# A change to a kernel

A Trainium2 kernel in raw Bass. Each change is traced through the code before it is run; then its result is given, and at the end why.

## The inputs

From the reference program:

~~~python
D_MODEL = 1024
BATCH = 1
SEQ = 512
DEPTH = 1
HEAD_DIM = 64
BRANCH_W = D_MODEL // 4
N_BRANCH = 4
N_HEADS = BRANCH_W // HEAD_DIM
SC_K = 3
SB_BLOCK = 128
SSM_GROUPS = 2
SSM_STATE = 64
SSM_CONV_K = 4
SSM_CHUNK = 256
SSM_CONV_DIM = BRANCH_W + 2 * SSM_GROUPS * SSM_STATE
MOBA_BLOCK = 256
MOBA_TOPK = 3
MOBA_QCHUNK = 128
SEQ_MULTIPLE = 256
FFN_HIDDEN = ((8 * D_MODEL + 3 * 256 - 1) // (3 * 256)) * 256
RMS_EPS = 1e-6
W_A_IN = 3 * BRANCH_W
W_B_IN = 3 * BRANCH_W
W_C_IN = BRANCH_W + SSM_CONV_DIM + N_HEADS
W_D_IN = 3 * BRANCH_W
W_G_IN = N_BRANCH * D_MODEL
IN_SPLITS = [W_A_IN, W_A_IN + W_B_IN, W_A_IN + W_B_IN + W_C_IN,
             W_A_IN + W_B_IN + W_C_IN + W_D_IN]
N_IN = W_A_IN + W_B_IN + W_C_IN + W_D_IN + W_G_IN
CHUNK = 64
EPS = 1e-6
ATT_HEADS = 16
ATT_KV_HEADS = 2
ATT_GROUP = ATT_HEADS // ATT_KV_HEADS
ATT_WIDTH = ATT_HEADS * HEAD_DIM
KV_WIDTH = ATT_KV_HEADS * HEAD_DIM
WINDOW = 128
WINDOW_CHUNKS = WINDOW // CHUNK
ROPE_THETA = 500000.0
def setup_inputs(seed=0):
    out = dict(first_inputs(seed))
    for name, value in second_inputs(seed + 1).items():
        if name != "x":
            out[name + "_2"] = value
    return out
def setup_inputs(seed=0):
    import zlib
    import numpy as np
    out = dict(_drawn_inputs(seed))
    spreads = {}
    factors = {'ssm_conv_b': 4.486,
     'ssm_norm_g': 6.155,
     'norm2_g': 4.616,
     'final_g': 2.75,
     'norm_g_2': 3.039,
     'b_merge_2': 24.563,
     'att_sinks_2': 64.0,
     'sg_b_2': 2.889,
     'sg_ln_g_2': 8.0,
     'sg_ln_b_2': 28.96}
    for name, (base, spread) in spreads.items():
        noise = np.random.default_rng([zlib.crc32(name.encode()), seed]).standard_normal(out[name].shape)
        drawn = base * np.exp(spread * noise) if base else spread * noise
        out[name] = __import__('jax').numpy.asarray(drawn.astype(out[name].dtype))
    for name, factor in factors.items():
        out[name] = (out[name] * factor).astype(out[name].dtype)
    return out
~~~

## The kernel

This version passes the check below. Parts that the changes do not touch are left out, as marked.

~~~python
import numpy as np
import concourse.bass as bass
from concourse import mybir
from contextlib import ExitStack
SEQ, DM = 512, 1024
P = 128
KD = DM // P
TT = SEQ // P
HEADS, DH = 4, 64
BW = HEADS * DH
FFN = 2816
FT = FFN // P
# ... lines 13 to 28 left out
for _n, _w in (("g1", 8), ("ca", 6), ("cw", 16), ("cb", 4), ("ng", 2), ("dsk", 2), ("g2", 8), ("fg", 8),
               ("ng2", 8), ("bm", 16), ("fg2", 8), ("sink", 16), ("dtb", 4), ("alog", 4),
# ... lines 31 to 40 left out
def build_program(nc, x, par, cst1, cst2a, w_in, w_branch, w_o, w_gu, w_down, w_in2, sg_w, sg_b, ln_g,
# ... lines 42 to 46 left out
    ctx = ExitStack()
    with ctx:
        base = (nc.sbuf_base + 31) // 32 * 32
        def place(name, shape, kb, dt=f32):
            return nc.alloc_sbuf_tensor_at(name, shape, dt, offset=base + int(kb * KB))
        sems = {}
        def sem(name):
            if name not in sems:
                sems[name] = ctx.enter_context(nc.semaphore(name))
            return sems[name]
# ... lines 57 to 69 left out
        Z0 = 116.0
# ... lines 71 to 112 left out
        msq = place("msq", [P, 2, SEQ], Z0 + 28)
        mrs = place("mrs", [P, 2, SEQ], Z0 + 24)
        acc0 = place("acc0", [P, SEQ], Z0)
        sq0 = place("sq0", [P, 2, SEQ], Z0 + 2)
        ah = place("ah", [P, 8, SEQ], Z0, f32r)
        al = place("al", [P, 8, SEQ], Z0 + 16, f32r)
        fg_t = place("fg_t", [P, 2, SEQ], Z0 + 64)
        fu_t = place("fu_t", [P, 2, SEQ], Z0 + 68)
        acc1 = place("acc1", [P, SEQ], Z0 + 32)
        acc2 = place("acc2", [P, SEQ], Z0 + 34)
        sq1 = place("sq1", [P, 2, SEQ], Z0 + 36)
        sq2 = place("sq2", [P, 2, SEQ], Z0 + 40)
        r1 = place("r1", [P, SEQ], Z0 + 44)
        r2 = place("r2", [P, SEQ], Z0 + 46)
        cs2 = place("cs2", [P, 2, SEQ], 48)
        lng = place("lng", [P, DM], 52)
        lnb = place("lnb", [P, DM], 56)
        ath = place("ath", [P, KD, SEQ], Z0, f32r)
        atl = place("atl", [P, KD, SEQ], Z0 + 16, f32r)
        sgh = place("sgh", [P, KD, SEQ], Z0, f32r)
        sgl = place("sgl", [P, KD, SEQ], Z0 + 16, f32r)
        vg = place("vg", [P, TT, DM], Z0 + 32)
# ... lines 135 to 140 stand in the diff
        za = place("za", [P, 4, SEQ], Z0 + 56)
        za_last = place("za_last", [P, 2, SEQ], Z0 + 28)
        k2 = place("k2", [P, 2, SEQ], Z0 + 64)
        v2 = place("v2", [P, TT, GW], Z0 + 68)
        wp = place("wp", [P, 3, 2, 256], Z0 + 70)
        wpt = place("wpt", [P, 2, SEQ], Z0 + 76)
        att_t = place("att_t", [P, SEQ], Z0 + 80)
        g2t = place("g2t", [P, 2, SEQ], Z0 + 64)
        ub = place("ub", [P, 2, SEQ], Z0 + 64)
        zb = place("zb", [P, 2, SEQ], Z0 + 68)
        sgt = place("sgt", [P, 2, SEQ], Z0 + 72)
        y2h = place("y2h", [P, KD, SEQ], Z0 + 32, f32r)
        y2l = place("y2l", [P, KD, SEQ], Z0 + 64, f32r)
        D0 = Z0 + 82.25
        bsb = place("bsb", [P, 8, P], D0 + 1.5)
        wT = place("wT", [P, 8, P], D0 + 5.5)
        sgw = place("sgw", [P, 8, P], Z0 + 70)
        g4t = place("g4t", [P, 2, SEQ], D0 + 1.5)
        acc3 = place("acc3", [P, SEQ], Z0)
        sq3 = place("sq3", [P, 2, SEQ], Z0 + 2)
        fo = place("fo", [P, 2, SEQ], Z0 + 8)
        ot = place("ot", [P, TT, DM], Z0 + 16)
# ... lines 163 to 173 left out
        def pcol(name, i, n=1):
            return prm[:, PAR[name][0] + i:PAR[name][0] + i + n]
        ss = sml[:, 0:4]
        rcol = sml[:, 4:8]
        dtv = sml[:, 8:24]
        dta = sml[:, 24:40]
        dts = sml[:, 40:56]
        dts2 = sml[:, 56:72]
        dtq = sml[:, 72:88]
        adt = sml[:, 88:104]
        acs = sml[:, 104:120]
        ealog = sml[:, 120:124]
        fgng = sml[:, 124:132]
        mmx = sml[:, 132:136]
        mnm = sml[:, 136:140]
        mls = sml[:, 140:144]
        mrl = sml[:, 144:148]
        wmx = sml[:, 148:154]
        wnm = sml[:, 154:160]
        wls = sml[:, 160:166]
        wes = sml[:, 166:172]
        bns = sml[:, 172:220]
        mv = sml[:, 220:228]
        lrs = sml[:, 228:232]
# ... lines 198 to 215 stand in the diff
            return za[:, m % 4, :] if m < 6 else za_last[:, m - 6, :]
        def as_f32(ap):
            return ap.bitcast(f32)
        def outer(row):
            return row.rearrange("p (c q) -> p c q", q=P)[:, 0::3, :]
        def halves(bank, row):
            return (outer(row), outer(bank[0:64, :])), (row[:, P:3 * P], bank[64:P, P:3 * P])
        def head_rows(h):
            return slice(64 * (h % 2), 64 * (h % 2) + 64)
        def array_halves(h, q, k):
            own, other = head_rows(h), head_rows(h + 1)
            return (q[own, h // 2, :], k[own, h // 2, :]), (qs[other, h // 2, :], ks[other, h // 2, :])
        def cols(w, c0, n, k0=0, k=KD):
            return w[k0 * P:(k0 + k) * P, bass.ds(c0, n)].rearrange("(k p) c -> p k c", p=P)
        N_A = 12
        ORDER = (0, 2, 3, 1)
        N_B = 16
        n_b0, n_c0 = N_A, N_A + N_B
        n_d0 = n_c0 + 4
        ffn_units = []
        _n, _h = n_d0, 0
        for part in FFN_PARTS:
            ffn_units.append((_n, part, _h))
            _n += part + 4
            _h += part
        n_e0 = _n
        n_qz = n_e0 + 1
        n_vs = n_qz + 8
        n_ga = n_vs + 4
        n_uz = n_ga + 8
        n_gs = n_uz + 8
        n_o2 = n_gs + 8
        N_UNITS = n_o2 + 4
        def tiles_before(n):
# ... lines 250 to 258 stand in the diff
            return 16 * sum(dmas(m) for m in range(n % 2, n + 1, 2))
        block = ctx.enter_context(nc.Block())
        @block.sync
        def _(sp):
            def load_x(q):
                sp.dma_start(xtm[:, :, q * 256:(q + 1) * 256],
                             x[:, q * 256:(q + 1) * 256].rearrange("(t p) c -> p t c", p=P)).then_inc(sem(f"x_in{q}"), 16)
            def load(n, src, dst=None):
                sp.dma_start(raw[:, n % 2] if dst is None else dst, src).then_inc(sem(f"raw_in{n % 2}"), 16)
            def slot_free(n):
                if n >= 2:
                    sp.wait_ge(sem("lo_done"), 2 * (n - 1))
            a_cols = (IN_XA, IN_BG, IN_CG, IN_X, IN_BC, IN_Z, IN_QD, IN_KD, IN_VD, IN_QB, IN_KB, IN_VB)
            sp.dma_start(ident, cst1[:, 0:P]).then_inc(sem("ident_in"), 16)
            load_x(0)
            sp.dma_start(raw[:, 0, :, 0:P], cols(w_in, IN_XA, P)).then_inc(sem("first_raw"), 16)
            for q in range(1, 4):
                load_x(q)
            load(0, cols(w_in, IN_XA + P, P), raw[:, 0, :, P:])
            for n, c in enumerate(a_cols):
                if n >= 1:
                    slot_free(n)
                    load(n, cols(w_in, c, UC))
                if n == 1:
                    sp.dma_start(c1[:, P:], cst1[:, P:]).then_inc(sem("c1_in"), 16)
                    sp.dma_start(wdt_in[:, :, :], cols(w_in, IN_DT, HEADS)).then_inc(sem("wdt_in"), 16)
            def stream(n0, count, sources):
                with sp.Fori(0, count // 2) as i:
                    for j in range(2):
                        u, slot = 2 * i + j, (n0 + j) % 2
                        parts = sources(u, slot)
                        for src, _ in parts:
                            sp.lower_val(src.offset * 4)
                        sp.wait_ge(sem("lo_done"), 2 * u + 2 * (n0 - 1))
                        for src, dst in parts:
                            sp.dma_start(dst, src).then_inc(sem(f"raw_in{slot}"), 16)
# ... lines 295 to 298 left out
            def swap_rows(q, k):
                for half, whole in ((qs, q), (ks, k)):
                    for to in (0, 64):
                        sp.dma_start(half[to:to + 64, :, :], whole[64 - to:P - to, :, :]).then_inc(sem("swapped"), 16)
            for q, br in enumerate(ORDER[:2]):
                for u in range(4):
# ... lines 305 to 308 left out
                    if n == n_b0 + 1:
                        sp.wait_ge(sem("yc_lo"), 2)
                        sp.wait_ge(sem("tile_free"), tiles_before(8))
                        swap_rows(qd, kd)
                    if n == n_b0 + 5:
                        sp.wait_ge(sem("mo_s"), HEADS)
                        sp.wait_ge(sem("tile_free"), tiles_before(11))
# ... lines 316 to 319 left out
            sp.wait_ge(sem("tile_done"), tiles_before(n_c0))
            sp.dma_start(cs2[:, :, :], cst2a.rearrange("p (a s) -> p a s", a=2)).then_inc(sem("c2_in"), 16)
            sp.dma_start(lng[:, :], ln_g.partition_broadcast(P)).then_inc(sem("c2_in"), 16)
            sp.dma_start(lnb[:, :], ln_b.partition_broadcast(P)).then_inc(sem("c2_in"), 16)
            sp.wait_ge(sem("m_lo"), KD)
            sp.dma_start(bsb[:, :, :].rearrange("p g i -> p (g i)"), sg_b.partition_broadcast(P)).then_inc(sem("c2_in"), 16)
# ... lines 326 to 329 left out
                stream(n0 + part, 4, both(tiles_of(w_down, 0, h0, half), tiles_of(w_down, 0, h0 + half, part - half, raw, half)))
            slot_free(n_e0)
            for k in (0, 4):
                load(n_e0, cols(w_in2, I2_K, UC, k, 4), raw[:, n_e0 % 2, k:k + 4])
            sp.wait_ge(sem("tile_done"), tiles_before(n_e0))
            sp.dma_start(sgw[:, :, :], sg_w.rearrange("g i j -> i g j")).then_inc(sem("sgw_in"), 16)
            def stream_pairs(n0, first, second):
                with sp.Fori(0, 4) as p:
                    for j, (w, c0) in enumerate((first, second)):
                        slot = (n0 + j) % 2
                        src = cols(w, p * UC + c0, UC)
                        sp.lower_val(src.offset * 4)
                        sp.wait_ge(sem("lo_done"), 4 * p + 2 * (n0 + j - 1))
                        sp.dma_start(raw[:, slot], src).then_inc(sem(f"raw_in{slot}"), 16)
            def swap_rotary(p):
                sp.wait_ge(sem("tile_free"), tiles_before(n_qz + 2 * p) + 2)
                for r in (0, 64):
                    for a, b in ((0, 8), (8, 0)):
                        sp.dma_start(rope_t[r + a:r + a + 8, :, :], rope_s[r + b:r + b + 8, :, :]).then_inc(sem("rope_in"), 16)
            for p in range(4):
                for j, c0 in enumerate((I2_Q, I2_ZA)):
                    n = n_qz + 2 * p + j
# ... lines 352 to 365 stand in the diff
            swap_rotary(3)
            for u in range(1, 4):
                slot_free(n_vs + u)
                load(n_vs + u, cols(w_in2, I2_VS + u * UC, UC))
            stream_pairs(n_ga, (w_in2, I2_GA), (w_ao, 0))
            stream_pairs(n_uz, (w_in2, I2_U), (w_in2, I2_ZS))
            stream_pairs(n_gs, (w_in2, I2_GS), (w_so, 0))
            stream(n_o2, 4, both(tiles_of(w_o2, 0)))
            for half in range(2):
                for c in range(2):
                    for t in (2 * half, 2 * half + 1):
                        sp.wait_ge(sem("out_act" if t % 2 else "out_dve"), 2 * half + c + 1)
                        sp.dma_start(out[t * P:(t + 1) * P, c * 512:(c + 1) * 512], ot[:, t, c * 512:(c + 1) * 512])\
                            .then_inc(sem("o_out"), 16)
            sp.wait_ge(sem("o_out"), 128)
        @block.gpsimd
        def _(pool):
            def rest(n, s, with_b=False):
                pool.wait_ge(sem("hi_done"), n + 1)
                if with_b:
                    a = lambda t: t[:, s].rearrange("p k c -> p (k c)")
                    nc.gpsimd.tensor_tensor(a(wlo_b), a(raw_b), as_f32(a(whi_b)), ALU.subtract)
# ... lines 388 to 426 left out
        def _(pe):
            mm = nc.tensor.matmul
            def gemm_fm(T, n, s, xh, xl, kts, col, first, whi_=whi, wlo_=wlo, hooks=None, ready=None):
                bank = bank_of(T) if isinstance(T, int) else G[T[1]]
                Tv = T if isinstance(T, int) else T[0]
                if not isinstance(T, int) or T >= 4:
                    pe.wait_ge(sem("tile_free"), free_before(T) if isinstance(T, int) else Tv - 3)
# ... lines 434 to 454 left out
                pe.wait_ge(sem("tile_free"), free_before(T))
# ... lines 456 to 480 left out
                    pe.wait_ge(sem("tile_free"), free_before(tiles_before(n) + j))
# ... lines 482 to 500 left out
            def turn_in(m):
                pe.wait_ge(sem(f"x_in{m // 2}"), 16)
                for t in range(TT):
                    last = nc.tensor.transpose((G + M)[m][:, t * P:(t + 1) * P], xtm[:, t, m * P:(m + 1) * P], ident)
                last.then_inc(sem("xT_ps"), 1)
            def first_tile():
                bank = G[0]
# ... lines 508 to 597 left out
                    pe.wait_ge(sem("tile_free"), tiles_before(9))
# ... lines 599 to 616 left out
            def attend(bank, v, probs, h, done):
                for n, (a, w) in enumerate(REG):
                    vals = v[:, n, h * DH:(h + 1) * DH]
# ... lines 620 to 634 left out
                    pe.wait_ge(sem("tile_free"), tiles_before(12))
# ... lines 636 to 720 left out
            unit_last_k(n_e0, hh, hl, KD, ("h_lo", 2 * KD), sum_both, 1)
            def turn_rows():
# ... lines 723 to 729 left out
                last.then_inc(sem("wT_ps"), 1)
            def turn_keys():
                pe.wait_ge(sem("rcol_read"), 1)
                pe.wait_ge(sem("tile_free"), tiles_before(n_e0) + 2)
# ... lines 734 to 739 left out
            def w_scores(s):
# ... lines 741 to 743 left out
                if s == 0:
                    pe.wait_ge(sem("k_ready"), 1)
                if s == 1:
                    pe.wait_ge(sem("tile_free"), tiles_before(n_qz + 2))
                if s >= 2:
                    pe.wait_ge(sem("w_p"), s - 1)
                kv = m // 4
                for i in range(2):
# ... lines 752 to 754 left out
                    for h in range(2):
                        r = slice(64 * h, 64 * h + 64)
                        last = mm(w_bank(s)[64 * i:64 * i + 64, h, lo:192], q2[r, m % 4, n * 64:n * 64 + 64],
                                  k2[r, kv, k0 * 64:n * 64 + 64], start=True, stop=True)
                last.then_inc(sem("w_ps"), 1)
            def w_turn(s):
# ... lines 761 to 764 left out
                for h in range(2):
                    for kb_ in keys_of(c):
                        last = nc.tensor.transpose(M[2][:, (2 * h + kb_) * P:(2 * h + kb_ + 1) * P],
                                                   wp[:, s % 3, h, kb_ * P:(kb_ + 1) * P], ident)
                last.then_inc(sem("w_t"), 1)
            def w_values(s):
# ... lines 771 to 774 left out
                kv = m // 4
                for h in range(2):
                    for kb_ in keys_of(c):
                        last = mm(M[3][64 * h:64 * h + 64, c * P:(c + 1) * P], v2[:, c - 1 + kb_, kv * DH:(kv + 1) * DH],
# ... lines 779 to 793 left out
            for p in range(4):
                n = n_qz + 2 * p
# ... lines 796 to 811 left out
            unit_fm(n_ga, hooks={4: w_slot})
            unit_last_k(n_ga + 1, ath, atl, KD, ("at_lo", 0))
            pairs_after_first(n_ga, ath, atl)
            for p in range(4):
                unit_fm(n_uz + 2 * p)
                if p == 0:
                    pe.wait_ge(sem("vb_ready"), TT)
                    pe.wait_ge(sem("wT_copied"), 2)
                for j in range(2):
# ... lines 821 to 823 left out
                    for t in range(TT):
                        last = mm(M[m % 2][:, t * P:(t + 1) * P], vg[:, t, m * P:(m + 1) * P], wT[:, m, :],
# ... lines 826 to 838 left out
            def last_tile(m, half):
                T, n = LAST + 2 * half + m - 6, N_UNITS - 1
                o = G[T % 4][:, 0:HALF]
                tok, col = slice(half * HALF, (half + 1) * HALF), (m - 6) * P
                pe.wait_ge(sem("tile_free"), T - 3)
# ... lines 844 to 890 left out
        def _(act):
# ... lines 892 to 904 left out
            def link(ins):
                links[0] += 1
                ins.then_inc(sem("act_link"), 1)
                act.wait_ge(sem("act_link"), links[0])
            def rsqrt(dst, mean_of, n):
                link(fn(dst, mean_of, ACT.Ln, scale=1.0 / n, bias=pcol("eps", 0)))
# ... lines 911 to 916 left out
            for m in range(KD):
# ... lines 918 to 921 left out
                fn(hh[:, m, :], (G + M)[m][:, :], ACT.Copy, scale=pcol("g1", m)).then_inc(sem("h_hi"), 1)
# ... lines 923 to 934 left out
            fn(ealog, pcol("alog", 0, 4), ACT.Exp).then_inc(sem("ealog"), 1)
# ... lines 936 to 1023 left out
                            act.wait_ge(sem("tile_free"), tiles_before(5) + i - 3)
# ... lines 1025 to 1041 left out
                    act.wait_ge(sem("tile_free"), tiles_before(n) + 2 * j + 1)
# ... lines 1043 to 1048 left out
            for p in range(4):
                for j in range(2):
# ... lines 1051 to 1053 left out
                    act.wait_ge(sem("tile_free"), tiles_before(n_c0) + m + 1)
                    if m >= 2:
                        act.wait_ge(sem("acc0"), m - 1)
                    fn(hh[:, m, :], xT[:, m, :], ACT.Copy, scale=pcol("g2", m)).then_inc(sem("h_hi"), 1)
# ... lines 1058 to 1061 left out
            for f, (n0, part, h0) in enumerate(ffn_units):
# ... lines 1063 to 1066 left out
                        act.wait_ge(sem("tile_free"), 4 * i + tiles_before(n) + 1)
                        fn(fg_t[:, n % 2, :], fg_t[:, n % 2, :], ACT.Silu).then_inc(sem("gate_act"), 1)
                if f < len(FFN_PARTS) - 1:
                    with act.Fori(0, 2) as i:
                        for j in range(2):
                            split(n0 + part + j + 1, i)
                    continue
                for m in range(KD):
                    n = n0 + part + m // 2
                    if m % 2 == 0:
                        split(n + 1)
                    act.wait_ge(sem("tile_free"), tiles_before(n) + m % 2 + 1)
                    if m >= 2:
                        act.wait_ge(sem("acc2"), m - 1)
                    fn(hh[:, m, :], xT[:, m, :], ACT.Copy, scale=fgng[:, m:m + 1]).then_inc(sem("h_hi"), 1)
                    fn(sq1[:, m % 2, :], xT[:, m, :], ACT.Square)
                    fn(sq2[:, m % 2, :], xT[:, m, :], ACT.Square, scale=pcol("fg", m)).then_inc(sem("sq12"), 1)
            split(n_e0 + 1)
            act.preload_act_table_set(EXP_LN)
            act.wait_ge(sem("norm_ps"), 2)
            link(fn(r1[:, :], M[0][:, :], ACT.Ln, scale=1.0 / DM, bias=pcol("eps", 0)))
            fn(r2[:, :], r1[:, :], ACT.Exp, scale=-1.0).then_inc(sem("rms12"), 1)
            act.wait_ge(sem("rms12"), 1)
            fn(r1[:, :], r1[:, :], ACT.Exp, scale=-0.5).then_inc(sem("rms12"), 1)
# ... lines 1091 to 1096 stand in the diff
                b, m = 2 * (s % 3), s // TT
                for h in range(2):
                    p = w_bank(s)[:, h, w_from(s):]
                    fn(p, p, ACT.Exp, bias=wnm[:, b + h:b + h + 1], accum_out=wls[:, b + h:b + h + 1])
                for h in range(2):
                    last = fn(w_cols(s, 1)[:, h:h + 1], pcol("sink", 2 * m + h), ACT.Exp, bias=wnm[:, b + h:b + h + 1])
                last.then_inc(sem("w_e"), 1)
            def w_turned(s):
                act.wait_ge(sem("w_t"), s + 1)
                if s >= 2:
                    act.wait_ge(sem("w_v"), s - 1)
                if s % TT == 0:
                    for h in range(2):
                        last = fn(wpt[:, s % 2, (2 * h + 1) * P:(2 * h + 2) * P], M[2][:, (2 * h + 1) * P:(2 * h + 2) * P], ACT.Copy)
                else:
                    last = fn(wpt[:, s % 2, :], M[2][:, :], ACT.Copy)
                last.then_inc(sem("w_pt"), 1)
            def w_out(m):
                act.wait_ge(sem("w_o"), m + 1)
                fn(ath[:, m, :], att_t[:, :], ACT.Copy).then_inc(sem("at_hi"), 1)
            def w_slot():
                i = pos[0]
# ... lines 1119 to 1127 left out
            def attention_gate(m):
                act.wait_ge(sem("tile_free"), tiles_before(n_qz + m // 2 * 2 + 1) + m % 2 + 1)
# ... lines 1130 to 1132 left out
            for p in range(4):
                n = n_qz + 2 * p
# ... lines 1135 to 1150 left out
            split(n_ga + 1)
# ... lines 1152 to 1154 left out
                act.wait_ge(sem("tile_free"), tiles_before(n_vs + 4))
# ... lines 1156 to 1158 left out
            def gates(n0, buf, i0, bias0):
                for p in range(4):
                    for u in range(2):
                        if n0 != n_ga or p + u > 0:
                            split(n0 + 2 * p + u + 1)
                        if u == 0:
                            for j in range(2):
                                m = 2 * p + j
                                act.wait_ge(sem("tile_free"), tiles_before(n0 + 2 * p) + j + 1)
                                fn(buf[:, j, :], buf[:, j, :], ACT.Sigmoid, bias=pcol("bm", bias0 + m)).then_inc(sem("gm_act"), 1)
# ... lines 1169 to 1173 left out
            gates(n_ga, g2t, 0, 0)
# ... lines 1175 to 1178 left out
                    act.wait_ge(sem("tile_free"), tiles_before(n) + j + 1)
# ... lines 1180 to 1182 left out
                    act.wait_ge(sem("tile_free"), tiles_before(n + 1) + j + 1)
# ... lines 1184 to 1191 left out
                act.wait_ge(sem("tile_free"), count)
# ... lines 1193 to 1228 left out
        def _(dve):
            v = nc.vector
            tt, ts, stt = v.tensor_tensor, v.tensor_scalar, v.scalar_tensor_tensor
            links = [0]
            def link(ins):
                links[0] += 1
                ins.then_inc(sem("dve_link"), 1)
                dve.wait_ge(sem("dve_link"), links[0])
            def tile_ready(T):
                dve.wait_ge(sem("tile_done"), T + 1)
            def scaled(T, dst, scale=None):
                tile_ready(T)
                if scale is None:
                    ins = tt(dst, bank_of(T)[:, :], R[:, :], ALU.mult)
                else:
                    ins = stt(out=dst, in0=bank_of(T)[:, :], scalar=scale, in1=R[:, :], op0=ALU.mult, op1=ALU.mult)
                ins.then_inc(sem("tile_free"), 1)
                dve.wait_ge(sem("tile_free"), T + 1)
            def scaled_tm(T, dsts, w):
                tile_ready(T)
                for i, (t, dst) in enumerate(dsts):
                    last = ts(dst, G[T % 4][:, i * w:(i + 1) * w], rcol[:, t:t + 1], None, ALU.mult)
                last.then_inc(sem("tile_free"), 1)
# ... lines 1252 to 1254 left out
            for m in range(KD):
                dve.wait_ge(sem("h_hi"), m + 1)
                stt(out=hl[:, m, :], in0=(G + M)[m][:, :], scalar=pcol("g1", m), in1=as_f32(hh[:, m, :]),
                    op0=ALU.mult, op1=ALU.subtract).then_inc(sem("h_lo"), 1)
                for g in {0: (0,), 1: (1,), KD - 1: (2, 3)}.get(m, ()):
                    v.tensor_copy(xT[:, g, :], G[g][:, :]).then_inc(sem("xg_kept"), 1)
            ts(half_c, pcol("cw", 0, 20), 0.5, None, ALU.mult)
            tt(fgng, pcol("fg", 0, 8), pcol("ng2", 0, 8), ALU.mult)
            dve.wait_ge(sem("rcol"), 1)
            for t in range(TT):
                last = ts(xbuf[:, t, 0:P], ident, rcol[:, t:t + 1], None, ALU.mult)
# ... lines 1266 to 1271 left out
            v.tensor_reduce(one_of_32, ident.rearrange("p (g c) -> p c g", g=4)[:, 0:HEADS, :], AX.X, ALU.add)
            dve.wait_ge(sem("wdt_in"), 16)
            tt(wdt[:, :, 0:HEADS], wdt_in[:, :, :], pcol("g1", 0, KD).unsqueeze(2).broadcast_to((P, KD, HEADS)), ALU.mult)\
                .then_inc(sem("wdt"), 1)
            def conv_a(f):
                link(tt(cbuf[:, f, 2:], cbuf[:, f, 2:], xa[:, f, :], ALU.mult))
                link(ts(xa[:, f, :], cbuf[:, f, 0:SEQ], pcol("ca", f), None, ALU.mult))
                for k in (1, 2):
                    link(stt(out=xa[:, f, :], in0=cbuf[:, f, k:k + SEQ], scalar=pcol("ca", 2 * k + f), in1=xa[:, f, :],
                             op0=ALU.mult, op1=ALU.add))
                tt(xa[:, f, :], xa[:, f, :], bgate[:, f, :], ALU.mult).then_inc(sem("ya"), 1)
            def silu_out(i, dst, val):
                dve.wait_ge(sem("sig"), i + 1)
                stt(out=dst, in0=etmp[:, :], scalar=1.0, in1=val, op0=ALU.add, op1=ALU.mult).then_inc(sem("silu"), 1)
            conv_dst = [xs[:, 0, :], xs[:, 1, :], bm[:, :], cm[:, :]]
            def conv_c(f):
                d = conv_dst[f]
                link(ts(d, xbuf[:, f, 0:SEQ], half_c[:, f:f + 1], half_c[:, 16 + f:17 + f], ALU.mult, ALU.add))
                for k in (1, 2, 3):
                    last = stt(out=d, in0=xbuf[:, f, k:k + SEQ], scalar=half_c[:, 4 * k + f:4 * k + f + 1], in1=d, op0=ALU.mult, op1=ALU.add)
# ... lines 1292 to 1297 left out
            def st_dtT():
                dve.wait_ge(sem("dtT_ps"), 1)
                for t in range(TT):
                    a = slice(t * HEADS, (t + 1) * HEADS)
                    last = tt(dtv[:, a], M[0][:, a], pcol("dtb", 0, 4), ALU.add)
                last.then_inc(sem("dt_f"), 1)
                dve.wait_ge(sem("dt_f"), 2)
                link(ts(dts, dtv, -1.0, None, ALU.mult))
                tt(dta, dtv, dts, ALU.max).then_inc(sem("dt_abs"), 1)
                dve.wait_ge(sem("dt_exp"), 1)
                link(ts(dts, dta, 2.0, None, ALU.add))
# ... lines 1309 to 1311 left out
                link(ts(dtq, dts2, 1.0 / 17, None, ALU.mult))
                for d in (15, 13, 11, 9, 7, 5, 3):
                    link(stt(out=dtq, in0=dtq, scalar=1.0 / d, in1=dts2, op0=ALU.add, op1=ALU.mult))
                link(stt(out=dtq, in0=dtq, scalar=1.0, in1=dts, op0=ALU.add, op1=ALU.mult))
                link(ts(dtv, dtv, 0.0, None, ALU.max))
                link(stt(out=dtv, in0=dtq, scalar=2.0, in1=dtv, op0=ALU.mult, op1=ALU.add))
                dve.wait_ge(sem("ealog"), 1)
                stt(out=adt.rearrange("p (t h) -> p t h", h=HEADS), in0=dtv.rearrange("p (t h) -> p t h", h=HEADS), scalar=-1.0,
# ... lines 1320 to 1328 left out
            def st_xsT():
                for b in range(2):
                    dve.wait_ge(sem("xsT_ps"), b + 1)
                    for i in range(2):
                        t = 2 * b + i
                        d = dtv[:, t * HEADS:(t + 1) * HEADS].unsqueeze(2).broadcast_to((P, HEADS, DH))
# ... lines 1335 to 1346 left out
            def st_mh1(h):
# ... lines 1348 to 1352 left out
                for n, (a, w) in enumerate(REG):
                    last = ts(dec[:, a:a + w], M[3][:, n * P:SEQ], acs[:, n * HEADS + h:n * HEADS + h + 1], 0.0,
# ... lines 1355 to 1361 left out
            def st_mh2(h):
# ... lines 1363 to 1365 left out
                for part, acc in halves(M[0], xs[r, f, :]):
                    last = stt(out=part, in0=part, scalar=prm[r, PAR["dsk"][0] + f:PAR["dsk"][0] + f + 1], in1=acc, op0=ALU.mult, op1=ALU.add)
# ... lines 1368 to 1372 left out
            def st_mn(g):
                dve.wait_ge(sem("yrstd"), g + 1)
                stt(out=sz[:, g, :], in0=sz[:, g, :], scalar=pcol("ng", g), in1=mrs[:, g, :], op0=ALU.mult, op1=ALU.mult)\
# ... lines 1376 to 1378 left out
            def st_mo1(h):
                dve.wait_ge(sem("mo_s"), h + 1)
                for c in range(TT):
                    b, o = QBANK[c]
                    diag = M[b][:, o + c * P:o + (c + 1) * P]
                    last = tt(diag, diag, negmask, ALU.add)
# ... lines 1385 to 1391 left out
                ts(mnm, mmx, -1.0, None, ALU.mult).then_inc(sem("mo_nm"), 1)
                dve.wait_ge(sem("mo_e"), h + 1)
                link(v.reciprocal(mrl, mls))
                for c in range(TT):
                    a, w = QREG[c]
                    last = ts(mp[:, a:a + w], mp[:, a:a + w], mrl[:, c:c + 1], None, ALU.mult)
# ... lines 1398 to 1407 left out
            def st_st1(h):
                dve.wait_ge(sem("st_ln"), h + 1)
                for b, c, a, w in RUNS:
                    last = stt(out=stsp[:, a:a + w], in0=M[b][:, c:c + w], scalar=0.0, in1=stl[:, a:a + w], op0=ALU.max, op1=ALU.add)
# ... lines 1412 to 1415 left out
                for b, c, a, w in RUNS:
                    stt(out=stl[:, a:a + w], in0=M[b][:, c:c + w], scalar=0.0, in1=stl[:, a:a + w], op0=ALU.min, op1=ALU.subtract)
# ... lines 1418 to 1434 left out
            for n in range(N_A):
                for j in range(2):
# ... lines 1437 to 1455 left out
                    elif n in (6, 9):
                        scaled(T, (qd if n == 6 else qb)[:, j, :], DH ** -0.5)
# ... lines 1458 to 1467 left out
            for i in range(N_B):
                n, br = n_b0 + i, i // 4
                for j in range(2):
                    t, T = 2 * i + j, tiles_before(n_b0 + i) + 2 * j
                    m, g = t % KD, gt[:, t % 2, :]
                    tile_ready(T)
                    tt(g, G[T % 4][:, :], R[:, :], ALU.mult).then_inc(sem("tile_free"), 1)
                    dve.wait_ge(sem("gate"), t + 1)
                    tile_ready(T + 1)
                    if br == 0:
                        stt(out=merged[:, m, :], in0=g, scalar=1.0, in1=G[(T + 1) % 4][:, :], op0=ALU.add, op1=ALU.mult)\
                            .then_inc(sem("tile_free"), 1)
                    else:
                        stt(out=g, in0=g, scalar=1.0, in1=G[(T + 1) % 4][:, :], op0=ALU.add, op1=ALU.mult)\
                            .then_inc(sem("tile_free"), 1)
                        dve.wait_ge(sem("tile_free"), T + 2)
                        last = tt(merged[:, m, :], merged[:, m, :], g, ALU.add)
                        if br == 3:
                            last.then_inc(sem("m_sum"), 1)
                            for mm_ in ([m - 1] if m else []) + ([m] if m == KD - 1 else []):
                                dve.wait_ge(sem("m_hi"), mm_ + 1)
                                stt(out=ml[:, mm_, :], in0=merged[:, mm_, :], scalar=0.5, in1=as_f32(mh[:, mm_, :]),
# ... lines 1490 to 1493 left out
            def accumulate(acc, sq, m, name):
                if m == 0:
                    v.tensor_copy(acc[:, :], sq[:, 0, :]).then_inc(sem(name), 1)
                else:
                    dve.wait_ge(sem(name), m)
                    tt(acc[:, :], acc[:, :], sq[:, m % 2, :], ALU.add).then_inc(sem(name), 1)
            def add_residual(T, m):
                tile_ready(T)
                tt(xT[:, m, :], xT[:, m, :], G[T % 4][:, :], ALU.add).then_inc(sem("tile_free"), 1)
            for m in range(KD):
                add_residual(tiles_before(n_c0) + m, m)
                dve.wait_ge(sem("h_hi"), KD + m + 1)
                stt(out=hl[:, m, :], in0=xT[:, m, :], scalar=pcol("g2", m), in1=as_f32(hh[:, m, :]),
# ... lines 1507 to 1510 left out
            def hidden_pair(i, n0, h0, before):
                for j in range(2):
# ... lines 1513 to 1516 left out
                    tt(fg_t[:, s, :], G[T % 4][:, :], R[:, :], ALU.mult).then_inc(sem("tile_free"), 1)
                    dve.wait_ge(sem("tile_done"), 4 * i + T + 2)
                    tt(fu_t[:, s, :], G[(T + 1) % 4][:, :], R[:, :], ALU.mult).then_inc(sem("tile_free"), 1)
                    dve.wait_ge(sem("tile_free"), 4 * i + T + 2)
# ... lines 1521 to 1523 left out
                    ts(flat(ah), fu_t[:, s, :], 1.0, None, ALU.mult).then_inc(sem("dve_link"), 1)
                    dve.wait_ge(sem("dve_link"), 4 * i + before + 2 * j + 2)
                    tt(flat(al), fu_t[:, s, :], as_f32(flat(ah)), ALU.subtract).then_inc(sem("act_lo"), 1)
            for f, (n0, part, h0) in enumerate(ffn_units):
                with dve.Fori(0, part // 2) as i:
                    hidden_pair(i, n0, h0, links[0])
                links[0] += 2 * part
                T0 = tiles_before(n0 + part)
                if f < len(FFN_PARTS) - 1:
                    with dve.Fori(0, 2) as i:
                        for q in range(4):
                            tile = xT[:, bass.ds(4 * i + q, 1), :].rearrange("p a s -> p (a s)")
                            dve.wait_ge(sem("tile_done"), 4 * i + T0 + q + 1)
                            tt(tile, tile, G[(T0 + q) % 4][:, :], ALU.add).then_inc(sem("tile_free"), 1)
                    dve.wait_ge(sem("tile_free"), T0 + KD)
                    continue
                for m in range(KD):
                    add_residual(T0 + m, m)
                    dve.wait_ge(sem("h_hi"), 2 * KD + m + 1)
                    stt(out=hl[:, m, :], in0=xT[:, m, :], scalar=fgng[:, m:m + 1], in1=as_f32(hh[:, m, :]),
                        op0=ALU.mult, op1=ALU.subtract).then_inc(sem("h_lo"), 1)
                    dve.wait_ge(sem("sq12"), m + 1)
# ... lines 1546 to 1551 stand in the diff
            dve.wait_ge(sem("rms12"), 3)
            tt(R[:, :], r1[:, :], r2[:, :], ALU.mult).then_inc(sem("R3"), 1)
            T = tiles_before(n_e0)
            dve.wait_ge(sem("c2_in"), 64)
            tile_ready(T)
            dve.wait_ge(sem("R3"), 1)
# ... lines 1558 to 1564 stand in the diff
                    last = stt(out=k2[64 * half:64 * half + 64, kv, :], in0=G[T % 4][r, :], scalar=DH ** -0.5, in1=cs2[r, 0, :],
                               op0=ALU.mult, op1=ALU.mult)
            last.then_inc(sem("tile_free"), 1)
            tile_ready(T + 1)
# ... lines 1569 to 1587 stand in the diff
                dve.wait_ge(sem("k_ready"), 1)
            pos = [0]
            def w_soft(s):
                b, m = 2 * (s % 3), s // TT
                dve.wait_ge(sem("w_ps"), s + 1)
                if s % TT == 0:
                    link(v.memset(w_bank(s)[0:64, :, 64:P], NEG))
                link(v.reduce_max(w_cols(s, 0), w_bank(s)[:, :, w_from(s):], AX.X))
                stt(out=wnm[:, b:b + 2], in0=w_cols(s, 0), scalar=-1.0, in1=less_sink[:, 2 * m:2 * m + 2],
                    op0=ALU.mult, op1=ALU.min).then_inc(sem("w_nm"), 1)
            def w_norm(s):
                b, sl, lo = 2 * (s % 3), s % 3, w_from(s)
                dve.wait_ge(sem("w_e"), s + 1)
                link(tt(w_cols(s, 2), w_cols(s, 1), wls[:, b:b + 2], ALU.add))
                link(v.reciprocal(wls[:, b:b + 2], w_cols(s, 2)))
                if s >= 3:
                    dve.wait_ge(sem("w_t"), s - 2)
                for i in range(2):
                    r = slice(64 * i, 64 * i + 64)
                    last = tt(wp[r, sl, :, 64 * i + lo:64 * i + 192], w_bank(s)[r, :, lo:],
                              wls[r, b:b + 2].unsqueeze(2).broadcast_to((64, 2, 192 - lo)), ALU.mult)
                last.then_inc(sem("w_p"), 1)
# ... lines 1610 to 1621 left out
                if between:
                    between()
                if i % 2 == 0:
                    for s in (i, i + 1):
                        if s < STEPS:
                            w_norm(s)
                if i % TT == 3 and i >= 7:
                    w_out((i - 7) // TT)
                if i % TT == 0 and i >= 8:
                    w_rest((i - 8) // TT)
                pos[0] += 1
            def gate_attention(p):
                for m in (2 * p, 2 * p + 1):
                    dve.wait_ge(sem("za_e"), m + 1)
                    stt(out=za_tile(m), in0=za_e[:, m % 2, :], scalar=1.0, in1=za_tile(m), op0=ALU.add, op1=ALU.mult)\
                        .then_inc(sem("za"), 1)
                dve.wait_ge(sem("za"), 2 * p + 2)
            for p in range(4):
                n = n_qz + 2 * p
                def take_q(j):
                    T = tiles_before(n) + j
                    tile_ready(T)
                    tt(rope_s[:, j, :], bank_of(T)[:, :], cs2[:, 1, :], ALU.mult)
                    tt(rope_q[:, j, :], bank_of(T)[:, :], cs2[:, 0, :], ALU.mult).then_inc(sem("tile_free"), 1)
                def finish_q():
                    dve.wait_ge(sem("rope_in"), 128 + 64 * (p + 1))
                    b = 2 * p % 4
                    tt(q2[:, b:b + 2, :], rope_q[:, :, :], rope_t[:, :, :], ALU.add).then_inc(sem("q_ready"), 1)
                    dve.wait_ge(sem("q_ready"), p + 1)
                def take_za(j):
                    m, T = 2 * p + j, tiles_before(n + 1) + j
                    tile_ready(T)
                    if 4 <= m < 6:
                        dve.wait_ge(sem("w_o"), m - 3)
                    scaled(T, za_tile(m), 0.5)
                def scale_x(j):
                    m = 2 * p + j
# ... lines 1659 to 1672 stand in the diff
                w_slot()
                w_slot(lambda: take_q(1))
                gate_attention(p - 1)
                finish_q()
                w_slot()
                take_za(0)
                w_slot(lambda: scale_x(0))
                w_slot()
                take_za(1)
                scale_x(1)
            dve.wait_ge(sem("x_scaled"), KD)
            for p in range(4):
                n = n_vs + p
                for j in range(2):
                    T = tiles_before(n) + j
                    w_slot()
                    tile_ready(T)
                    for i in range(2):
                        t = (T % 2) * 2 + i
                        last = ts(vg[:, t, p * UC:(p + 1) * UC], bank_of(T)[:, i * UC:(i + 1) * UC], rcol[:, t:t + 1], None, ALU.mult)
                    last.then_inc(sem("tile_free"), 1)
                    dve.wait_ge(sem("tile_free"), T + 1)
# ... lines 1695 to 1699 left out
            def layer_norm_stats():
# ... lines 1701 to 1708 left out
                link(ts(lrs, mv.rearrange("p (t a) -> p t a", a=2)[:, :, 1], EPS, None, ALU.add))
                v.reciprocal(lrs, lrs).then_inc(sem("ln_var"), 1)
                dve.wait_ge(sem("ln_rs"), 1)
            def layer_norm(t):
                link(ts(vg[:, t, :], vg[:, t, :], mv[:, 2 * t:2 * t + 1], lrs[:, t:t + 1], ALU.subtract, ALU.mult))
                link(tt(vg[:, t, :], vg[:, t, :], lng[:, :], ALU.mult))
                tt(vg[:, t, :], vg[:, t, :], lnb[:, :], ALU.add).then_inc(sem("vb_ready"), 1)
            def gates(n0, buf, second):
                for p in range(4):
# ... lines 1718 to 1724 left out
                    for j in range(2):
                        m, T = 2 * p + j, tiles_before(n + 1) + j
                        dve.wait_ge(sem("gm_act"), m + 1 + (KD if second else 0))
                        tile_ready(T)
                        if not second:
                            tt(y2[:, m, :], G[T % 4][:, :], buf[:, j, :], ALU.mult).then_inc(sem("tile_free"), 1)
                            dve.wait_ge(sem("tile_free"), T + 1)
                        else:
                            tt(buf[:, j, :], G[T % 4][:, :], buf[:, j, :], ALU.mult).then_inc(sem("tile_free"), 1)
                            dve.wait_ge(sem("tile_free"), T + 1)
                            tt(y2[:, m, :], y2[:, m, :], buf[:, j, :], ALU.add).then_inc(sem("y2_sum"), 1)
                            dve.wait_ge(sem("y2_hi"), m + 1)
                            tt(y2l[:, m, :], y2[:, m, :], as_f32(y2h[:, m, :]), ALU.subtract).then_inc(sem("y2_lo"), 1)
            gates(n_ga, g2t, False)
            for p in range(4):
# ... lines 1740 to 1744 left out
                for j in range(2):
# ... lines 1746 to 1748 left out
                    ins = tt(d.rearrange("p (t i) -> p t i", t=TT), M[m % 2][:, :].rearrange("p (t i) -> p t i", t=TT),
                             bsb[:, m, :].unsqueeze(1).broadcast_to((P, TT, P)), ALU.add)
# ... lines 1751 to 1759 left out
            def last_sum(T, m, tok):
                width = tok.stop - tok.start
                tile_ready(T)
                tt(xT[:, m, tok], xT[:, m, tok], G[T % 4][:, 0:width], ALU.add).then_inc(sem("tile_free"), 1)
                dve.wait_ge(sem("tile_free"), T + 1)
                if m >= 2:
                    dve.wait_ge(sem("o_ps"), m - 1)
                ts(fo[:, m % 2, tok], xT[:, m, tok], pcol("fg2", m), None, ALU.mult).then_inc(sem("fo"), 1)
            def rows_out(t):
                for c in (0, 512):
                    o = ot[:, t, c:c + 512]
                    ts(o, o, rcol[:, t:t + 1], None, ALU.mult).then_inc(sem("out_dve"), 1)
# ... lines 1772 to 1775 left out
            for half in range(2):
# ... lines 1777 to 1780 left out
                tt(acc3[:, tok], acc3[:, tok], sq3[:, 0, tok], ALU.add).then_inc(sem("acc3"), 1)
# ... lines 1782 to 1813 left out
        np.repeat(np.asarray(ssm_d).reshape(2, 2).T, 64, axis=0), col(norm2_g), col(final_g), col(norm_g_2), col(b_merge_2),
        col(final_g_2), row(att_sinks_2), row(ssm_dt_bias), row(ssm_a_log),
        np.full((P, 1), EPS, np.float32)], axis=1))
# ... lines 1817 to 1831 left out
~~~

## The check

Each version is built for the chip and then run in the instruction-level simulator with its race detector on. The run must end, and the outputs must be finite and agree with the reference within bounds. A version can fail by a data race, a semaphore race, a deadlock, NaN or inf, wrong values, a read of memory that it has not written, or a refusal by the build. The simulator fills memory that was never written with NaN and refuses most reads of bytes that still belong to an earlier tile.

## Change 1, to the kernel above

~~~diff
--- before.py
+++ after.py
@@ -135,6 +135,8 @@
         rope_q = place("rope_q", [P, 2, SEQ], Z0 + 32)
         rope_t = place("rope_t", [P, 2, SEQ], Z0 + 36)
         rope_s = place("rope_s", [P, 2, SEQ], Z0 + 40)
+        key_s = place("key_s", [P, SEQ], Z0 + 80)
+        key_t = place("key_t", [P, 2, SEQ], Z0 + 28)
         za_e = place("za_e", [P, 2, SEQ], Z0 + 12)
         y2 = place("y2", [P, KD, SEQ], Z0 + 48)
         q2 = place("q2", [P, 4, SEQ], Z0 + 48)
@@ -198,18 +200,17 @@
         half_c = sml[:, 232:252]
         less_sink = sml[:, 132:148]
         one_of_32 = sml[:, 252:256]
-        G = [ctx.enter_context(nc.psum_tensor(f"gemm{i}", [P, 512], f32)) for i in range(2)]
-        gemm23 = ctx.enter_context(nc.psum_tensor("gemm23", [P, 1024], f32))
-        G = G + [gemm23[:, 0:512], gemm23[:, 512:1024]]
+        gemm01 = ctx.enter_context(nc.psum_tensor("gemm01", [P, 1024], f32))
+        G = [gemm01[:, 0:512], gemm01[:, 512:1024]] + [ctx.enter_context(nc.psum_tensor(f"gemm{i}", [P, 512], f32)) for i in (2, 3)]
         mix01 = ctx.enter_context(nc.psum_tensor("mix01", [P, 1024], f32))
         M = [mix01[:, 0:512], mix01[:, 512:1024]] + [ctx.enter_context(nc.psum_tensor(f"mix{i}", [P, 512], f32)) for i in (2, 3)]
         STEPS = KD * TT
         W_AT = ((12,), (4, 20), (12,), (4, 20))
         W_END = STEPS + 5
         def w_bank(s):
-            return (mix01, gemm23)[s % 2][:, :].rearrange("p (h c) -> p h c", h=2)[:, :, 0:192]
+            return (mix01, gemm01)[s % 2][:, :].rearrange("p (h c) -> p h c", h=2)[:, :, 0:192]
         def w_cols(s, i):
-            return (mix01, gemm23)[s % 2][:, 448 + 4 * i:448 + 4 * i + 2]
+            return (mix01, gemm01)[s % 2][:, 448 + 4 * i:448 + 4 * i + 2]
         def w_from(s):
             return 64 if s % TT == 0 else 0
         def za_tile(m):
@@ -250,9 +251,9 @@
             return 2 * n + 2 * min(max(n - n_b0, 0), N_B)
         LAST, HALF = tiles_before(N_UNITS - 1), SEQ // 2
         def bank_of(T):
-            return G[T % 2] if tiles_before(n_qz + 2) <= T < tiles_before(n_ga + 1) else G[T % 4]
+            return G[2 + T % 2] if tiles_before(n_qz + 2) <= T < tiles_before(n_ga + 1) else G[T % 4]
         def free_before(T):
-            return T - 1 if tiles_before(n_qz + 2) <= T < tiles_before(n_ga + 2) else T - 3
+            return T - 1 if tiles_before(n_qz + 3) <= T < tiles_before(n_ga + 1) else T - 3
         def raw_count(n):
             def dmas(m):
                 return 2 if n_b0 <= m < n_c0 or n_d0 <= m <= n_e0 else 1
@@ -352,14 +353,11 @@
                     slot_free(n)
                     load(n, cols(w_in2, c0 + p * UC, UC))
                     if p == 0 and j == 1:
-                        sp.wait_ge(sem("tile_free"), tiles_before(n_e0) + 1)
-                        for r in (0, 64):
-                            for a, b in ((0, 8), (8, 0)):
-                                for kv in range(2):
-                                    sp.dma_start(rope_t[r + a:r + a + 8, kv, :], rope_s[64 * kv + b:64 * kv + b + 8, 0, :])\
-                                        .then_inc(sem("rope_in"), 16)
+                        sp.wait_ge(sem("key_s"), 1)
+                        for a, b in ((0, 8), (8, 0)):
+                            for kv in range(2):
+                                sp.dma_start(key_t[a:a + 8, kv, :], key_s[64 * kv + b:64 * kv + b + 8, :]).then_inc(sem("rope_in"), 16)
                     if p >= 1 and j == 0:
-                        sp.wait_ge(sem("k_ready"), 1)
                         swap_rotary(p - 1)
             slot_free(n_vs)
             load(n_vs, cols(w_in2, I2_VS, UC))
@@ -1091,6 +1089,10 @@
             act.wait_ge(sem("n3_var"), 1)
             rsqrt(r2[:, :], r2[:, :], DM).then_inc(sem("rms12"), 1)
             act.preload_act_table_set(EXP_TANH)
+            act.wait_ge(sem("key_s"), 1)
+            for a, b in ((0, 8), (8, 0)):
+                for kv in range(2):
+                    act.dma_start(key_t[64 + a:72 + a, kv, :], key_s[64 * kv + b:64 * kv + b + 8, :]).then_inc(sem("rope_in"), 16)
             pos = [0]
             def w_exp(s):
                 act.wait_ge(sem("w_nm"), s + 1)
@@ -1546,6 +1548,7 @@
                     accumulate(acc1, sq1, m, "acc1")
                     accumulate(acc2, sq2, m, "acc2")
             dve.wait_ge(sem("acc1"), KD)
+            v.memset(key_t[:, :, :], 0.0)
             link(v.memset(rope_t[:, :, :], 0.0))
             dve.wait_ge(sem("rms12"), 1)
             tt(r2[:, :], M[1][:, :], r2[:, :], ALU.mult).then_inc(sem("n3_var"), 1)
@@ -1558,7 +1561,8 @@
             for i in range(2):
                 last = tt(cs2[:, i, :], cs2[:, i, :], R[:, :], ALU.mult)
             link(last)
-            stt(out=rope_s[:, 0, :], in0=G[T % 4][:, :], scalar=DH ** -0.5, in1=cs2[:, 1, :], op0=ALU.mult, op1=ALU.mult)
+            stt(out=key_s[:, :], in0=G[T % 4][:, :], scalar=DH ** -0.5, in1=cs2[:, 1, :], op0=ALU.mult, op1=ALU.mult)\
+                .then_inc(sem("key_s"), 1)
             for kv in range(2):
                 for half in range(2):
                     r = slice(64 * kv, 64 * kv + 64)
@@ -1569,19 +1573,21 @@
             tt(wpt[:, 0, :], G[(T + 1) % 4][:, :], R[:, :], ALU.mult).then_inc(sem("tile_free"), 1)
             dve.wait_ge(sem("rcol_ps"), 1)
             v.tensor_copy(rcol, M[2][:, :].rearrange("p (t c) -> p t c", t=TT)[:, :, 0]).then_inc(sem("rcol_read"), 1)
-            dve.wait_ge(sem("wT_ps"), 1)
-            for b in range(2):
-                last = v.tensor_copy(wT[:, 4 * b:4 * b + 4, :].rearrange("p g i -> p (g i)"), M[b][:, :])
-            last.then_inc(sem("wT_copied"), 1)
-            dve.wait_ge(sem("wT_copied"), 1)
-            v.memset(wT[64:P, :, 0:64], 0.0).then_inc(sem("wT_copied"), 1)
-            v.memset(wp[0:64, :, :, 192:256], 0.0)
-            v.memset(wp[64:P, :, :, 0:64], 0.0)
-            link(ts(less_sink, pcol("sink", 0, 16), -1.0, None, ALU.mult))
+            def mixing_weights():
+                dve.wait_ge(sem("wT_ps"), 1)
+                for b in range(2):
+                    last = v.tensor_copy(wT[:, 4 * b:4 * b + 4, :].rearrange("p g i -> p (g i)"), M[b][:, :])
+                last.then_inc(sem("wT_copied"), 1)
+                dve.wait_ge(sem("wT_copied"), 1)
+                v.memset(wT[64:P, :, 0:64], 0.0).then_inc(sem("wT_copied"), 1)
+            def attention_consts():
+                v.memset(wp[0:64, :, :, 192:256], 0.0)
+                v.memset(wp[64:P, :, :, 0:64], 0.0)
+                link(ts(less_sink, pcol("sink", 0, 16), -1.0, None, ALU.mult))
             def finish_keys():
                 dve.wait_ge(sem("rope_in"), 128)
                 dve.wait_ge(sem("tile_free"), tiles_before(n_e0) + 1)
-                tt(k2[:, :, :], k2[:, :, :], rope_t[:, :, :], ALU.add)
+                tt(k2[:, :, :], k2[:, :, :], key_t[:, :, :], ALU.add)
                 dve.wait_ge(sem("v2_ps"), 1)
                 last = v.tensor_copy(v2[:, :, :].rearrange("p t c -> p (t c)"), M[2][:, :])
                 last.then_inc(sem("k_ready"), 1)
@@ -1659,14 +1665,16 @@
                     stt(out=xT[:, m, :], in0=xT[:, m, :], scalar=pcol("fg", m), in1=r1[:, :], op0=ALU.mult, op1=ALU.mult)\
                         .then_inc(sem("x_scaled"), 1)
                 if p == 0:
-                    tile_ready(tiles_before(n))
+                    take_q(0)
+                    mixing_weights()
+                    take_q(1)
                     finish_keys()
-                    take_q(0)
-                    take_q(1)
+                    attention_consts()
+                    take_za(0)
                     finish_q()
-                    for j in range(2):
-                        take_za(j)
-                        scale_x(j)
+                    scale_x(0)
+                    take_za(1)
+                    scale_x(1)
                     continue
                 w_slot()
                 take_q(0)
~~~

### Trace

1. The diff in order.
- New `key_s` (Z0+80, 2 KiB) and `key_t` (Z0+28, 4 KiB).
- PSUM pair `gemm23` becomes `gemm01`; `w_bank` and `w_cols` follow it.
- `bank_of` uses G[2]/G[3] in the two-bank range; `free_before` gets new bounds.
- SP: the key swap waits on `key_s` and issues 4 DMAs to `key_t` instead of 8 to `rope_t`; `sp.wait_ge(sem("k_ready"), 1)` before `swap_rotary(p - 1)` is removed.
- ACT: 4 key DMAs on `rope_in`.
- DVE: memset of `key_t`, the key product goes to `key_s`, `mixing_weights` and `attention_consts` become functions, `finish_keys` adds `key_t`, and the p = 0 order changes.

2. SBUF spans. `key_t` covers Z0+28..32, which is `al[:, 6:8]`, `za_last` and the tail of `atl`. Does the memset hit `al` while TensorE reads it? It follows `dve.wait_ge(sem("acc1"), KD)`, and the same queue has already passed `add_residual(T0 + 7, 7)` with `tile_ready`, so the last matmul on `al` is complete. `za_last` is first written at m = 6, in p = 3, and `atl` with the attention output; `key_t` is last read in p = 0. `key_s` covers Z0+80..82, below D0 = Z0+82.25 and above `wpt` (76..80). `att_t` shares it, but is written only after attention has run on finished keys. Both spans hold.

3. Bank numbers. Let K = `tiles_before(n_e0)` = 2*n_e0 + 32. With 22 FFN units plus 4 per part, n_e0 is even, so K % 4 = 0. K and V tiles use G0, G1. K+2, K+3 (q of p = 0) use G2, G3. K+4, K+5 (za) use G0, G1. `tiles_before(n_qz + 2)` = K+6, so K+6 uses G2 and K+7 uses G3, whose last tiles were K+2 and K+3. `free_before(K+6)` = K+3 means that K+2 is freed, which is right. K+8 is at `tiles_before(n_qz + 3)`; it uses G2 after K+6, and its bound K+7 is right. The last two-bank tiles are K+26 and K+27. K+28 is G0 again.

4. Attention on `gemm01`. Step 1 is the first odd step. It waits `tile_free >= tiles_before(n_qz+2)` = K+6, so K+4 and K+5 have been evacuated from G0 and G1. At the upper end, K+28 writes G0, where step 31 lived. `unit_fm(n_ga, hooks={4: w_slot})` stands before `unit_last_k(n_ga + 1, ...)` on TensorE. The final turn reads `wp` written under `w_p`, after the last `w_bank` read; the inner waits of `w_turn` are left out, but slot order on PE points the same way. Nothing printed breaks the bank exchange.

5. Key contents. Four rectangles go to `key_t` rows 0..15 from SP and four to rows 64..79 from ACT, each waiting `key_s >= 1`, which the producing `stt` raises on completion. The remaining rows are zero from the memset, which is earlier on DVE than a linked instruction. The row map (a from b, with source 64*kv) matches the old one with r = 0 and 64. No NaN arises here.

6. Reordered DVE work. `take_q(0)` writes `rope_s` and `rope_q` before the keys are finished. Does it damage the keys' partners? They now sit in `key_s` and `key_t`, so it does not. `attention_consts` clears `wp` (Z0+70..76), over `sgw`; `mixing_weights` has already waited `wT_ps`, after which TensorE has read `sgw`. `k_ready` still follows the copies out of M[0] and M[1]. A cycle would need TensorE to require `k_ready` before K+2 or K+3; the first printed need is `w_scores(0)`. The exact PE order there is left out.

7. Semaphore `rope_in`. Increments: 4 x 16 from SP and 4 x 16 from ACT for keys, 128 in total; then `swap_rotary(0)` adds 4 x 16, reaching 192. Waits: `finish_keys` needs 128, `finish_q` for p = 0 needs 192. Can `swap_rotary(0)` be in flight before `finish_keys` passes? Previously `sp.wait_ge(sem("k_ready"), 1)` held it back, and `k_ready` is raised only after the 128 wait. That line is gone.

8. Remaining guards on `swap_rotary(0)`. At p = 1, j = 0, SP passes `slot_free(n_qz + 2)`, which is `lo_done >= 2*(n_qz+1)`. That counts weight splits, not DMA completions of keys. Then `swap_rotary` waits `tile_free >= tiles_before(n_qz) + 2` = K+4. The DVE order is `take_q(0)`, `mixing_weights()`, `take_q(1)`, `finish_keys()`. The count K+4 comes with `take_q(1)`, before `finish_keys` begins. So SP may issue the four query DMAs while DVE stands at `rope_in >= 128`.

9. Example. Seven key DMAs have landed (112) and one ACT key DMA is outstanding. A query DMA lands: 128. `finish_keys` passes and adds `key_t` while rows of it are still being written. Does queue order exclude this? The Trainium skill's page "DMA: Bandwidth & Descriptors" says that completion is not FIFO per issuing engine and that two in-flight DMAs sharing one semaphore can fill a count early. Half of the key DMAs are moreover on ACT, with no wait between them and SP's later ones. Nothing closes this.

10. Later trips. `swap_rotary(1)` needs K+8, which `take_q(1)` of p = 1 gives. That is after `finish_q` of p = 0 waited for all 192, so counts 256, 320 and 384 are each clean. `rope_t` is likewise read before it is rewritten. Only the 128 wait is exposed.

11. Weighing. The PSUM exchange and SBUF spans appear sound. The certain structural fault is that `rope_in >= 128` can be met by increments of two unordered groups, key swaps and query swaps. Its consequence is an early read of `key_t`, but the ambiguous wait itself comes first. In the simulator's usual timing the keys may well land first, so values could stay right; the detector is expected to report the semaphore.

Verdict before the run: it fails with a semaphore race (chance of passing: 12 in 100).

### Result

The version failed with a semaphore race.

~~~text
SemaphoreRace: SP (I-634) increments semaphore 120:rope_in from 128 to 144 and is not ordered after DVE (I-9799)'s wait for it >= 128, which can be met by SP (I-627) (incremented it to 16), Activation (I-7954) (incremented it to 32), SP (I-628) (incremented it to 48), Activation (I-7955) (incremented it to 64), SP (I-629) (incremented it to 80), Activation (I-7956) (incremented it to 96), SP (I-630) (incremented it to 112), Activation (I-7957) (incremented it to 128) and also by Activation (I-7954) (incremented it to 32), SP (I-628) (incremented it to 48), Activation (I-7955) (incremented it to 64), SP (I-629) (incremented it to 80), Activation (I-7956) (incremented it to 96), SP (I-630) (incremented it to 112), Activation (I-7957) (incremented it to 128) and this update: on hardware the wait may pass after either.
~~~

## Trying a fix

Steps 7 to 9 found this. I-634 is a `swap_rotary(0)` increment; I-9799 is the 128 wait in `finish_keys`; the eight listed increments are the key swaps. A repair must order query swaps after those increments; waiting on SP needs neither `k_ready` nor another semaphore.

~~~diff
--- before.py
+++ after.py
@@ -359,4 +359,5 @@
                                 sp.dma_start(key_t[a:a + 8, kv, :], key_s[64 * kv + b:64 * kv + b + 8, :]).then_inc(sem("rope_in"), 16)
                     if p >= 1 and j == 0:
+                        sp.wait_ge(sem("rope_in"), 128)
                         swap_rotary(p - 1)
             slot_free(n_vs)
~~~

The first query swap is now issued only after all eight key increments, so none of its increments can stand in for one that `finish_keys` counts. Later swaps already follow the previous `finish_q`. The new wait should not deadlock: the key DMAs need `key_s`, raised before any p = 1 load is required. Counts and space are unchanged. The remaining risk is a second fault behind this one, in the bank exchange or the left-out TensorE order. Chance of passing: 83 in 100.

The patched version passed the check.

The run confirms that the version builds and passes the check; it was not run on a chip. The patch cures the fault: the query increments now come after the eight that `finish_keys` counts. It gives up a possible overlap of key and query swaps, since SP, with all its later loads, also waits for ACT's key DMAs. Only the p = 1 wait is needed. The sentence "A repair must order query swaps after those increments" was too strict: giving the key swaps a semaphore of their own would also have removed the race. That it cannot deadlock rested partly on left-out lines.

## Why change 1 failed

Where DMAs share a semaphore, as here, an increment that a wait did not count is safe only if it is ordered after the wait or after the increments that the wait counted. The removed `sp.wait_ge(sem("k_ready"), 1)` gave the first order, because `k_ready` is raised only after the 128 wait. In the old p = 0 order `finish_keys()` also came before `take_q(1)`, so the `tile_free` wait in `swap_rotary` gave the same order by itself. The change moved `take_q(1)` ahead of `finish_keys()` as well, and only with both orders gone does the race arise. The patched line gives the second.

The Trainium skill's page "DMA: Bandwidth & Descriptors" states the danger: in-flight DMAs that share a semaphore can let a wait pass before an earlier one has landed. On a chip `k2` could then add `key_t` rows not yet written by the swap. That harm was not run.

The trace in hindsight. The forecast of the failure was right; steps 7 to 9 decided it. Step 4's upper end and step 6's TensorE order rested on left-out lines; the patched version keeps those hunks and passed, which supports them for the simulator only.

To carry over. When a change removes or moves a wait, moves work whose count another wait relies on, or splits DMAs over two queues, list every increment of the shared semaphore that is not ordered after each wait on it, and check that only the intended ones can reach its value.
